# A change to a kernel

A Trainium2 kernel in raw Bass. Each change is traced through the code before it is run; then its result is given, and at the end why.

## The inputs

From the reference program:

~~~python
D_MODEL = 1024
BATCH = 1
SEQ = 128
DEPTH = 2
DEC_BATCH = 1
DEC_SEQ = 512
PAST_LEN = 128
GRID_W = 64
CHUNK = 128
EPS = 1e-6
GMLP_GROUPS = 4
GMLP_W = 256
CONV_W = 256
CONV_K = 31
RET_HEADS = 4
RET_DK = 64
RET_DV = 64
RET_W = RET_HEADS * RET_DV
MLA_HEADS = 4
MLA_Q_LORA = 192
MLA_KV_LORA = 128
MLA_NOPE = 64
MLA_ROPE = 32
MLA_V = 64
MLA_W = MLA_HEADS * MLA_V
MIX_W = GMLP_W + CONV_W + RET_W + MLA_W
ROPE_THETA = 10000.0
N_EXPERTS = 16
EXPERT_FF = 1024
EC_CAPACITY = 2
IN_SIZES = (GMLP_W, GMLP_W, CONV_W, CONV_W, RET_HEADS * RET_DK, RET_HEADS * RET_DK, RET_W, RET_W, RET_W, MLA_Q_LORA, MLA_KV_LORA, MLA_ROPE)
IN_W = sum(IN_SIZES)
F32 = jnp.float32
kernel_name = 'hybrid_prefix_diffusion_trunk'
~~~

The reference program's inputs, by name, type and shape:

~~~text
x_prompt: float32 [1, 128, 1024]
x_sample: float32 [1, 512, 1024]
cache_mla_ckv: float32 [1, 2, 128, 128]
cache_mla_kpe: float32 [1, 2, 128, 32]
state_ret: float32 [1, 2, 2, 4, 64, 64]
c: float32 [1, 1024]
c_ctx: float32 [1024]
w_mod: float32 [2, 1024, 6144]
b_mod: float32 [2, 6144]
norm1_g: float32 [2, 1024]
w_in: float32 [2, 1024, 2656]
sg_norm_g: float32 [2, 256]
sg_w: float32 [2, 4, 128, 128]
sg_b: float32 [2, 4, 128]
conv_w: float32 [2, 31, 256]
conv_b: float32 [2, 256]
conv_ln_g: float32 [2, 256]
conv_ln_b: float32 [2, 256]
conv_pw: float32 [2, 256, 256]
ret_decay_f: float32 [2, 4]
ret_decay_b: float32 [2, 4]
ret_gn_g: float32 [2, 256]
q_norm_g: float32 [2, 192]
w_uq: float32 [2, 192, 384]
kv_norm_g: float32 [2, 128]
w_ukv: float32 [2, 128, 512]
w_out: float32 [2, 1024, 1024]
norm2_g: float32 [2, 1024]
router: float32 [2, 1024, 16]
w_gate: float32 [2, 16, 1024, 1024]
w_up: float32 [2, 16, 1024, 1024]
w_down: float32 [2, 16, 1024, 1024]
final_norm_g: float32 [1024]
~~~

## The kernel

This version passes the check below. Parts that the changes do not touch are left out, as marked.

~~~python
from contextlib import ExitStack
import concourse.bass as bass
from concourse import mybir
import numpy as np
F32 = mybir.dt.float32
U32 = mybir.dt.uint32
ALU = mybir.AluOpType
ACT = mybir.ActivationFunctionType
AX = mybir.AxisListType
P = 128
D = 1024
KD = D // P
DEPTH = 2
TS, TP = 4, 1
NT = TS + TP
CTX = TS
NTOK = NT * P
NKEY = NTOK + P
SAMPLE, PROMPT = TS * P, TP * P
HEADS = 4
GW = 256
# ... lines 22 to 25 left out
CVAL = CROW - 2 * PAD
CPROMPT = SAMPLE + 2 * PAD
QL, KL, ROPE, NOPE, QK = 192, 128, 32, 64, 96
MLA_IN = QL + KL + ROPE
EXPERTS, FF = 16, 1024
KF = FF // P
CAPS, CAPP = 64, 16
HALFW = 512
QW = 256
STRIP = 32
SLOTS = CAPS + STRIP
GROWS = CAPS + CAPP
# ... lines 38 to 46 left out
NSTREAM = 3
# ... lines 48 to 170 left out
LAST = EXPERTS - 1
# ... lines 172 to 181 left out
def spans(sizes):
    out, at = {}, 0
# ... lines 184 to 192 left out
START = 1
class Jobs:
    def __init__(self, jobs, moe, per_expert, done, out, ahead=0):
        self.at = {j: i for i, j in enumerate(jobs)}
# ... lines 197 to 207 left out
    def claim(self, pe, l, job, e=0):
        pe.wait_ge(self.out_sem[self.buf(job)], START + self.half(l, job, e))
    def finish(self, ins):
        ins.then_inc(self.done_sem, 1)
    def wait(self, eng, l, job, e=0):
        eng.wait_ge(self.done_sem, START + self.full(l, job, e) + 1)
    def take(self, ins, job):
        ins.then_inc(self.out_sem[self.buf(job)], 1)
    def taken(self, eng, l, job, e=0):
        eng.wait_ge(self.out_sem[self.buf(job)], START + self.half(l, job, e) + 1)
    def layers_taken(self, eng, l):
        for s in self.out_sem:
            eng.wait_ge(s, START + l * (self.layer // 2) + self.ahead // 2)
    def layers_done(self, eng, l):
        eng.wait_ge(self.done_sem, START + l * self.layer + self.ahead)
    def start(self, eng):
        for s in (self.done_sem, *self.out_sem):
            eng.sem_inc(s, START)
class Chain:
    def __init__(self, eng, sem, per_layer):
        self.eng, self.sem, self.per_layer = eng, sem, per_layer
        self.base, self.n = 0, 0
    def start_layer(self, l, before=0):
# ... lines 231 to 243 left out
def build(nc, io):
    ctx = ExitStack()
    with ctx:
        def sb(name, n):
            return ctx.enter_context(nc.sbuf_tensor(name, [P, n], F32))[:, :]
        def sem(name):
            return ctx.enter_context(nc.semaphore(name))
        def carve(region, at, *dims, parts=(0, P)):
            n = int(np.prod(dims))
            v = region[parts[0]:parts[1], at:at + n]
            names = " ".join(f"d{i}" for i in range(len(dims)))
            return v.rearrange(f"p ({names}) -> p {names}", **{f"d{i}": d for i, d in enumerate(dims)}) if len(dims) > 1 else v
# ... lines 256 to 261 left out
        h_r = sb("ht", KD * NTOK)
# ... lines 263 to 272 left out
        def con(name, *dims, parts=(0, P)):
            return carve(con_r, CAT[name][0], *(dims or (CONSTS[name],)), parts=parts)
        ident, mean_w = con("ident"), con("mean")
# ... lines 276 to 315 left out
        qhT = carve(ring_r, LAT0, HEADS, NTOK, parts=(0, QK))
# ... lines 317 to 351 left out
        g1b = carve(h_r, 0, 2, D)
        qTd = carve(h_r, 2 * D, 2, NG, SAMPLE)
        otmp = carve(h_r, 2 * D, 2, HALFW)
        sret = carve(h_r, 2 * D + 2 * NG * SAMPLE, TS, 2, NG, NOPE)
# ... lines 356 to 362 left out
        moe_at = [0]
        def moe(*dims, parts=(0, P)):
            at = moe_at[0]
            moe_at[0] += int(np.prod(dims))
            assert moe_at[0] <= KD * NTOK
            return carve(h_r, at, *dims, parts=parts)
        g2l, g2q = moe(HALFW), moe(QW)
        ye, yep = moe(HALFW), moe(QW)
        xT = moe(KD, SLOTS)
        HIDDEN0 = moe_at[0]
# ... lines 373 to 385 stand in the diff
        token_no = xn_r[:, CTX * D:CTX * D + SAMPLE]
        last_lat = xn_r[:, CTX * D + SAMPLE:CTX * D + 2 * SAMPLE]
        rows_h = nc.dram_tensor("moe_rows", (NTOK, D), F32, kind="Internal").ap()
        sums_h = nc.dram_tensor("moe_sums", (NTOK + DUMMY, D), F32, kind="Internal").ap()
        psW = ctx.enter_context(nc.psum_tensor("wide", [P, 2, 1024], F32))[:, :, :]
        psT = ctx.enter_context(nc.psum_tensor("turned", [P, 2, 512], F32))[:, :, :]
        psN = ctx.enter_context(nc.psum_tensor("narrow", [P, 2, 512], F32))[:, :, :]
        W = Jobs(W_JOBS, 0, 0, sem("wide_done"), [sem("wide_out0"), sem("wide_out1")])
        T = Jobs(T_JOBS, T_MOE, T_EXPERT, sem("turned_done"), [sem("turned_out0"), sem("turned_out1")])
        N = Jobs(N_JOBS, 0, 0, sem("narrow_done"), [sem("narrow_out0"), sem("narrow_out1")])
        s_consts, s_cond = sem("consts_landed"), sem("cond_landed")
        s_x = [sem(f"x_landed{t}") for t in range(NT)]
# ... lines 398 to 403 stand in the diff
        s_slot = [sem(f"slot_landed{i}") for i in range(RING)]
        s_gu_used, s_dn_used = sem("gateup_used"), sem("down_used")
        s_cond_ready, s_passed = sem("cond_ready"), sem("waits_passed")
        s_dve = sem("vector_step")
        s_mixed = sem("spatial_out")
        s_unit_sq, s_ss, s_rstd, s_xn_act = sem("unit_squares"), sem("squares_added"), sem("rstd_ready"), sem("xn_by_scalar")
# ... lines 410 to 433 left out
        s_silu, s_hm, s_ye, s_yep = sem("silu_ready"), sem("hidden_ready"), sem("latent_rows_out"), sem("context_rows_out")
# ... lines 435 to 437 left out
        def bank(R, job, rows=P):
            return {id(W): psW, id(T): psT, id(N): psN}[id(R)][0:rows, R.buf(job), :]
# ... lines 440 to 443 left out
        def value_parts(j):
            if j == LAST_VALUES:
                dst, n = yT[:, 3 * NG:4 * NG, SAMPLE:NTOK], NG
            else:
                c, t = divmod(j, TS)
                dst, n = yT[:, 3 * NG + c:3 * NG + c + 1, t * P:(t + 1) * P], 1
            o = bank(N, f"pv.{j}")
            return dst, *(o[:, i * n * P:(i + 1) * n * P].rearrange("p (c n) -> p c n", c=n) for i in range(2))
        def sum_job(t, c):
            return COMBINED + 2 * TURNED_TILES.index(t) + c
        def context_part(c, i):
            return bank(T, sum_job(CTX, c))[:, 0:QW] if i == 0 else psW[:, 0, c * HALFW:c * HALFW + QW]
# ... lines 456 to 464 left out
        def _(sp):
            for R, _jobs in RINGS:
                R.start(sp)
            for s in (s_silu, s_hm, s_ye, s_yep):
                sp.sem_inc(s, START)
# ... lines 470 to 472 left out
            for t in range(NT):
                src = io["x_prompt"][0] if t == CTX else io["x_sample"][0, t * P:(t + 1) * P]
                sp.dma_start(x[:, t, :], src).then_inc(s_x[t], 16)
            sp.wait_ge(s_consts, 16)
            def load_head(l, u):
                slot = u - NSTREAM
                sp.wait_ge(s_gu_used, l * EXPERTS * KD + 2 * (slot // 2) + 2)
                settle(sp)
                sp.dma_start(ring[:, slot], mod_part(l, u)).then_inc(s_head[slot], 16)
# ... lines 482 to 489 left out
            def load_unit(l, n):
# ... lines 491 to 498 left out
                if kind == "mod":
                    dst = stream[:, n % NSTREAM].rearrange("p k n -> p (k n)").rearrange("p (k n) -> p k n", k=2)
                    sp.dma_start(dst, mod_part(l, which)).then_inc(s_unit[n % NSTREAM], 16)
# ... lines 502 to 504 left out
                src = {"in": in_h, "out": out_h}[kind][bass.ds(l, 1), :, :, lo:lo + w]
                sp.dma_start(stream[:, n % NSTREAM, :, 0:w], src.rearrange("l p k n -> (l p) k n")).then_inc(s_unit[n % NSTREAM], 16)
            def load_params(l):
                sp.dma_start(par_r[:, NGAIN:], io["params"][bass.ds(l, 1), :, NGAIN:].rearrange("l p n -> (l p) n")).then_inc(s_params, 16)
            def load_gains(l):
                sp.dma_start(par_r[:, 0:NGAIN], io["params"][bass.ds(l, 1), :, 0:NGAIN].rearrange("l p n -> (l p) n")).then_inc(s_gains, 16)
            def load_slot(l, e, slot):
                weights, pair = (io[("w_gate", "w_up")[slot % 2]], slot // 2) if slot < KD else (io["w_down"], slot - KD)
                src = weights[bass.ds(l, 1), bass.ds(e, 1), 2 * P * pair:2 * P * (pair + 1), :]
                sp.dma_start(ring[:, slot].rearrange("p r n -> p (r n)"), src.rearrange("l e (p r) n -> (l e p) (r n)", r=2)).then_inc(s_slot[slot], 16)
            def load_second(l, e, j):
                src = io["w_down"][bass.ds(l, 1), bass.ds(e, 1), 2 * P * j:2 * P * (j + 1), :]
                sp.dma_start(second[:, j].rearrange("p r n -> p (r n)"), src.rearrange("l e (p r) n -> (l e p) (r n)", r=2)).then_inc(s_second[j], 16)
# ... lines 518 to 530 left out
            def layer(l, more):
                for n in range(NSTREAM + 2, NUNIT):
                    load_unit(l, n)
                    if n == UNITS.index(("out", NSTREAM - 1)):
                        T.wait(sp, l, f"ro.{CTX}.1")
                        settle(sp)
                        src = out_h[bass.ds(l, 1), :, :, NSTREAM * GW:(NSTREAM + 1) * GW]
                        sp.dma_start(out3, src.rearrange("l p k n -> (l p) k n")).then_inc(s_out3, 16)
# ... lines 539 to 580 left out
                sp.wait_ge(s_dn_used, (l * EXPERTS + LAST) * 4)
                sp.wait_ge(s_added, 16 * LAST * l + 16 * LAST)
                settle(sp)
                for t in range(NT):
                    if t == CTX:
                        sp.wait_ge(s_ctx_added, 16 * LAST * l + 16 * LAST)
# ... lines 587 to 610 left out
            for t in range(NT):
                sp.wait_ge(s_y[t], 1)
                dst = io["y_prompt"][0] if t == CTX else io["y_sample"][0, t * P:(t + 1) * P]
                sp.dma_start(dst, xn[:, t, :]).then_inc(s_ystored, 16)
            sp.wait_ge(s_ystored, NT * 16)
        @block.tensor
        def _(pe):
# ... lines 618 to 736 left out
            def latents(l):
# ... lines 738 to 744 left out
                rows = [ctxt[:, t, :] for t in range(TS)] + [cache, ctxt[:, CTX, :]]
# ... lines 746 to 911 left out
            def retention(l):
# ... lines 913 to 915 left out
                for t in range(NT):
# ... lines 917 to 919 left out
                    for d in dirs:
                        for c in range(NG):
                            for half in range(2):
                                h = 2 * c + half
                                at = (d * NG + c) * 64
# ... lines 925 to 997 left out
            def tile_logits(l, i):
# ... lines 999 to 1006 left out
                at = t * EXPERTS if s_ else 0
# ... lines 1008 to 1051 left out
            def first_context_gate_up(l):
# ... lines 1053 to 1057 left out
                for k in range(KD):
# ... lines 1059 to 1061 left out
                    for w in range(2):
                        for q in range(4):
                            ins = mm(o[q * STRIP:(q + 1) * STRIP, w * QW:(w + 1) * QW], xT[:, k, CAPS:SLOTS],
                                     gate_up(k, w)[:, q * QW:(q + 1) * QW], start=(k == 0 and w == 0), stop=(k == KD - 1 and w == 1))
                W.finish(ins)
            def turn_first_context_hidden(l):
# ... lines 1068 to 1070 left out
                for j in range(QW // P):
                    ins = nc.tensor.transpose(bank(T, "ht0")[:, j * P:(j + 1) * P], hmp[:, j * P:(j + 1) * P], ident)
                T.finish(ins)
            def first_context_down(l):
                T.taken(pe, l, "ht0")
                N.claim(pe, l, "dn0")
                for k in range(KF):
                    if k % 2 == 0:
                        pe.wait_ge(s_slot[KD + k // 2], (DOWN_FIRST * l + 1) * 16)
                    q_, j = divmod(k, QW // P)
                    for q in range(4):
                        ins = mm(bank(N, "dn0")[q * STRIP:(q + 1) * STRIP, 0:QW], hmpT[:, j, q_ * STRIP:(q_ + 1) * STRIP], ring[:, KD + k // 2, k % 2, q * QW:(q + 1) * QW],
                                 start=(k == 0), stop=(k == KF - 1))
                N.finish(ins)
            def router_bias(l):
# ... lines 1086 to 1093 left out
                for s_ in range(2):
                    ins = mm(bank(N, "bias")[:, s_ * EXPERTS:(s_ + 1) * EXPERTS], ident[0:2, s_:s_ + 1].broadcast_to([2, P]), bias_rows[0:2, :], start=True, stop=True)
                N.finish(ins)
            def choose(l, which):
# ... lines 1098 to 1102 left out
                o = bank(T, "afft.s", 2 * STRIP)
                transposes(l, "afft.s", [(o[:, n * P:(n + 1) * P], aff[:, 2 * n:2 * n + 2, :].rearrange("p a e -> p (a e)")) for n in range(2)])
            def turn_tables(l):
                pe.wait_ge(s_chosen, l + 1)
                T.claim(pe, l, "tables")
                settle(pe)
                o = bank(T, "tables")
# ... lines 1110 to 1116 stand in the diff
                W.claim(pe, l, "g2.s")
                o = bank(W, "g2.s")
                for k in range(KD):
                    ins = nc.tensor.transpose(o[:, k * P:(k + 1) * P], modT[:, 5 * KD + k, 1:2].broadcast_to([P, P]), ident)
                W.finish(ins)
            def prompt_g2(l):
                W.claim(pe, l, "g2.p")
                o = bank(W, "g2.p")
                for j in range(QW // P):
                    for q in range(4):
                        col = modT[:, 5 * KD + q * (QW // P) + j, 0:1].broadcast_to([P, STRIP])
                        ins = mm(o[q * STRIP:(q + 1) * STRIP, j * P:(j + 1) * P], col, ident, start=True, stop=True)
                W.finish(ins)
            def turn_rows_in(l, e, ahead):
                pe.wait_ge(s_rows, (l * EXPERTS + e + ahead) * 16 + 16)
                for i in range(T_EXPERT):
# ... lines 1133 to 1136 left out
                    for k in range(4):
                        ins = nc.tensor.transpose(bank(T, job)[:, k * GROWS:(k + 1) * GROWS], rows[:, (4 * i + k) * P:(4 * i + k + 1) * P], ident[0:GROWS, 0:GROWS])
# ... lines 1139 to 1141 left out
            def latent_gate_up(m, first=False):
                for k in range(KD):
# ... lines 1144 to 1146 left out
                    for w in range(2):
                        for h in range(2):
                            ins = mm(psW[h * 64:(h + 1) * 64, 0, w * HALFW:(w + 1) * HALFW], xT[:, k, 0:CAPS], gate_up(k, w)[:, h * HALFW:(h + 1) * HALFW], start=(k == 0), stop=(k == KD - 1))
# ... lines 1150 to 1153 left out
            def context_gate_up(l, m, first_of_loop=False, turn=False):
                if not first_of_loop:
                    pe.wait_ge(s_hT, hidden_no(l, m - 1, 1))
                for k in range(KD):
                    for w in range(2):
                        for q in range(4):
                            ins = mm(psW[q * STRIP:(q + 1) * STRIP, 1, w * QW:(w + 1) * QW], xT[:, k, CAPS:SLOTS],
                                     gate_up(k, w)[:, q * QW:(q + 1) * QW], start=(k == 0 and w == 0), stop=(k == KD - 1 and w == 1))
# ... lines 1162 to 1167 stand in the diff
                for j in range(n):
                    ins = nc.tensor.transpose(dst[:, j * P:(j + 1) * P], src[:, j * P:(j + 1) * P], ident)
                ins.then_inc(s_turned, 1)
            def down_first(count):
                return lambda k: ring[:, KD + k // 2, k % 2, :], s_slot[KD:RING], count
            def down_second(count):
                return lambda k: second[:, k // 2, k % 2, :], s_second, count
            def latent_down(l, m, down, first=False, turn=False):
                pe.wait_ge(s_hT, hidden_no(l, m, 0, first))
                pe.wait_ge(s_ye, START + m)
                weights, landed, count = down
                for k in range(KF):
                    if k % 2 == 0:
                        pe.wait_ge(landed[k // 2], count * 16)
                    h_, j = divmod(k, HALFW // P)
                    for c in range(2):
                        ins = mm(psN[c * 64:(c + 1) * 64, 0, :], hmT[:, j, h_ * 64:(h_ + 1) * 64], weights(k)[:, c * HALFW:(c + 1) * HALFW], start=(k == 0), stop=(k == KF - 1))
# ... lines 1185 to 1187 left out
                        continue
                    if k == KF - 1:
                        ins.then_inc(s_lat_down, 1)
                    if turn and k == TURN_AFTER:
                        turn_hidden(l, m, 1)
            def context_down(l, m, down, blocks=range(KF)):
                pe.wait_ge(s_hT, hidden_no(l, m, 1))
                pe.wait_ge(s_yep, START + m)
                weights = down[0]
                for k in blocks:
                    q_, j = divmod(k, QW // P)
                    for q in range(4):
                        ins = mm(psW[q * STRIP:(q + 1) * STRIP, 1, HALFW:HALFW + QW], hmpT[:, j, q_ * STRIP:(q_ + 1) * STRIP], weights(k)[:, q * QW:(q + 1) * QW],
# ... lines 1201 to 1206 stand in the diff
                    T.taken(pe, l, i)
                latent_gate_up(m, True)
                turn_rows_in(l, 0, 1)
                turn_hidden(l, m, 0, True)
                N.taken(pe, l, "dn0")
                latent_down(l, m, down_first(DOWN_FIRST * l + 1), first=True)
            def expert(l, e, down, earlier):
                m = l * EXPERTS + e
                for i in range(T_EXPERT):
                    T.taken(pe, l, i, e)
                latent_gate_up(m)
                context_gate_up(l, m, first_of_loop=earlier is None)
                if earlier:
                    context_down(l, m - 1, earlier)
# ... lines 1221 to 1226 stand in the diff
                for i in range(T_EXPERT):
                    T.taken(pe, l, i, LAST)
                latent_gate_up(m)
                context_down(l, m - 1, earlier)
                context_gate_up(l, m, turn=True)
                latent_down(l, m, down, turn=True)
                context_down(l, m, down, range(KF // 2))
                pe.wait_ge(s_ye, START + m + 1)
# ... lines 1235 to 1238 left out
                pe.wait_ge(s_yep, START + m + 1)
                combine_context(l)
            def combine_latent(l, tiles):
                for t in tiles:
                    for c in range(2):
# ... lines 1244 to 1251 left out
                        mm(psW[:, 0, c * HALFW:(c + 1) * HALFW], sel, ye[p, :], start=True, stop=True).then_inc(s_odd_summed, 1)
            def combine_context(l):
# ... lines 1254 to 1256 left out
                for i in range(2):
                    for c in range(2):
                        q = 2 * c + i
                        p = slice(q * STRIP, (q + 1) * STRIP)
                        ins = mm(context_part(c, i), last_con[p, :], yep[p, :], start=True, stop=True)
# ... lines 1262 to 1265 left out
            for l in range(DEPTH):
                unit_no[0] = 0
                pe.wait_ge(s_ye, START + EXPERTS * l)
                for s in STEPS:
                    kind, _, arg = s.partition(":")
                    if kind == "norm1":
                        pe.wait_ge(s_yep, START + EXPERTS * l)
# ... lines 1273 to 1359 left out
        def _(act):
# ... lines 1361 to 1364 left out
            def norm_std(n):
                act.wait_ge(s_ss, n + 1)
                A(std, ss, ACT.Sqrt, scale=1.0 / D, bias=con("eps")).then_inc(s_std, 1)
# ... lines 1368 to 1423 left out
            def decays(l):
                A(lgt[:, 0, :], par("dec"), ACT.Exp, scale=float(np.log(2.0))).then_inc(s_dexp, 1)
# ... lines 1426 to 1458 left out
            def scales_out(l, j):
                dst, _, scales_ = value_parts(j)
                N.wait(act, l, f"pv.{j}")
                A(dst, scales_, ACT.Identity).then_inc(s_scales_out, 1)
# ... lines 1463 to 1473 left out
            for l in range(DEPTH):
                for s in STEPS:
# ... lines 1476 to 1485 left out
                    elif kind == "in":
# ... lines 1487 to 1499 left out
                        elif arg in ("u", "rq", "rk"):
                            dst = dict(u=uT, rq=qT, rk=kT)[arg]
# ... lines 1502 to 1507 left out
                        elif arg == "vg":
                            rows_out(l, "vg", vg)
                            act.wait_ge(s_vss, l + 1)
                            A(vstd, vss, ACT.Sqrt, scale=1.0 / GW, bias=con("eps")).then_inc(s_vstd, 1)
# ... lines 1512 to 1515 left out
                        if arg == "mla":
                            act.wait_ge(s_mss, l + 1)
                            A(mstd[:, 0, :], mss[:, 0, :], ACT.Sqrt, scale=1.0 / QL, bias=con("eps"))
                            A(mstd[:, 1, :], mss[:, 1, :], ACT.Sqrt, scale=1.0 / KL, bias=con("eps")).then_inc(s_mstd, 1)
                    elif kind == "latents":
                        act.wait_ge(s_lat, l + 1)
                        act.dma_start(io["new_ckv"][0, bass.ds(l, 1)].rearrange("l p n -> (l p) n"), ctxt[:, CTX, 0:KL]).then_inc(s_ctx_out, 16)
                        act.dma_start(io["new_kpe"][0, bass.ds(l, 1)].rearrange("l p n -> (l p) n"), ctxt[:, CTX, KL:KL + ROPE]).then_inc(s_ctx_out, 16)
# ... lines 1524 to 1530 left out
                        for i, (lo, hi) in enumerate(((0, 512), (512, NKEY))):
                            src = bank(T, f"kpe.{i}")[NOPE:QK, 0:hi - lo].unsqueeze(1).broadcast_to([ROPE, HEADS, hi - lo])
                            out(T, l, f"kpe.{i}", khT[NOPE:QK, :, lo:hi], src)
                    elif kind == "mla_q":
                        for j, n in enumerate((2, 2, 1)):
                            src = bank(W, f"q.{j}").rearrange("p (t n) -> p t n", t=2)[:, 0:n, 0:HEADS * QK]
# ... lines 1537 to 1570 left out
                    elif kind == "retention":
# ... lines 1572 to 1576 left out
                        for d in range(2):
                            dst = io["new_state"][0, bass.ds(l, 1), d].rearrange("l (c f) k e -> (l f k) c e", f=2)
                            act.dma_start(dst, kvs[:, CTX, d].rearrange("p (c e) -> p c e", c=NG)).then_inc(s_st_out, 16)
                        def ret_std(t):
                            act.wait_ge(s_ovar, l * NT + t + 1)
                            A(rdev[:, t, :], rvar[:, t, :], ACT.Sqrt, scale=1.0 / NOPE, bias=con("eps")).then_inc(s_ostd, 1)
# ... lines 1583 to 1603 left out
                    elif kind == "out":
# ... lines 1605 to 1616 left out
                        def routing(tiles, n):
                            act.wait_ge(s_ss2, n + 1)
                            A(std[:, tiles], ss[:, tiles], ACT.Sqrt, scale=1.0 / D, bias=con("eps")).then_inc(s_std2, 1)
# ... lines 1620 to 1640 left out
                    elif kind == "gu0":
                        W.wait(act, l, "gu0")
                        A(in_chunks(hmp), paired(bank(W, "gu0")[:, 0:QW]), ACT.Silu).then_inc(s_silu, 1)
# ... lines 1644 to 1662 left out
                def silu(m, part, first=False):
                    if part == 0:
# ... lines 1665 to 1668 left out
                        A(in_chunks(hm), paired(psW[:, 0, 0:HALFW]), ACT.Silu).then_inc(s_silu, 1)
                    else:
                        act.wait_ge(s_gu_used, (m + 2) * KD)
                        A(in_chunks(hmp), paired(psW[:, 1, 0:QW]), ACT.Silu).then_inc(s_silu, 1)
                def hidden_out(m, part, first=False):
                    act.wait_ge(s_turned, hidden_no(l, m, part, first))
                    if part == 0:
                        A(hmT.rearrange("p j c -> p (j c)"), psW[:, 0, 0:HALFW], ACT.Identity).then_inc(s_hT, 1)
                    else:
                        A(hmpT.rearrange("p j c -> p (j c)"), psW[:, 1, 0:QW], ACT.Identity).then_inc(s_hT, 1)
# ... lines 1679 to 1698 left out
            for t in range(NT):
# ... lines 1700 to 1702 left out
                A(std[:, t:t + 1], ss_unit[:, t, 0:1], ACT.Sqrt, scale=1.0 / D, bias=con("eps")).then_inc(s_last_std, 1)
# ... lines 1704 to 1707 left out
        def _(dve):
# ... lines 1709 to 1722 left out
            def modulation(l, lo, hi):
                for which, u in mod_steps(lo, hi):
# ... lines 1725 to 1735 left out
                    dst, src = mod_rows[:, g % 2, :], bank(N, job)[:, 0:GW]
# ... lines 1737 to 1742 left out
            def scales(l, dst, sc, gain):
                V.scalar_tensor_tensor(dst, sc, 1.0, gain.unsqueeze(2).broadcast_to([P, KD, 2]), ALU.add, ALU.mult).then_inc(s_scale, 1)
# ... lines 1745 to 1759 left out
            def decays(l):
                dve.wait_ge(s_dexp, l + 1)
                y, u, d, z, ln, lg = (lgt[:, i, :] for i in range(6))
                V.tensor_scalar(u, y, -1.0, 1.0, ALU.mult, ALU.add).then_inc(s_dec, 1)
# ... lines 1764 to 1773 left out
                V.tensor_scalar(kd[:, HEADS:2 * HEADS], lg[:, HEADS:2 * HEADS], con("kpos")[:, 1:2], None, ALU.mult).then_inc(s_lg, 1)
            def latents(l):
# ... lines 1776 to 1779 left out
                V.tensor_reduce(mss[:, 1, :], lat_sq[:, :, QL:QL + KL], AX.X, ALU.add).then_inc(s_mss, 1)
# ... lines 1781 to 1794 left out
                V.tensor_tensor(ctxt[:, :, 0:KL], ctxt[:, :, 0:KL], par("kvg").unsqueeze(1).broadcast_to([P, NT, KL]), ALU.mult).then_inc(s_lat, 1)
            def rotate_queries(l):
# ... lines 1797 to 1799 left out
                shape = [P, TS, HEADS, ROPE // 4]
# ... lines 1801 to 1806 left out
                V.tensor_tensor(q, q, rot_q, ALU.add).then_inc(s_qrot, 1)
# ... lines 1808 to 1813 left out
            def taps(l):
# ... lines 1815 to 1817 left out
                for k in range(TAPS):
                    for c in range(NG):
                        src = glu[:, c, k:k + CVAL]
# ... lines 1821 to 1829 left out
            def spatial_norm(l):
# ... lines 1831 to 1835 left out
                V.tensor_reduce(vss, sq, AX.X, ALU.add).then_inc(s_vss, 1)
                dve.wait_ge(s_vstd, l + 1)
                link(V.reciprocal(vrstd, vstd))
                V.tensor_tensor(vg, vg, vrstd.unsqueeze(2).broadcast_to([P, NT, GW]), ALU.mult).then_inc(s_vn, 1)
# ... lines 1840 to 1849 left out
            def mix_out(l):
# ... lines 1851 to 1853 left out
                for c in range(NG):
                    job = f"mix.{c}"
                    W.wait(dve, l, job)
                    src = bank(W, job)[:, 0:NTOK].rearrange("p (t n) -> p t n", t=NT)
                    dst = yT[:, c, :].rearrange("p (t n) -> p t n", t=NT)
# ... lines 1859 to 1862 left out
            def score_max(l, i):
# ... lines 1864 to 1867 left out
                src = o[:, 0:HEADS * P].rearrange("p (h n) -> p h n", h=HEADS) if h == "ctx" else o[:, 0:NTOK]
# ... lines 1869 to 1878 left out
            def values_out(l, j):
                job = f"pv.{j}"
                N.wait(dve, l, job)
                dst, o, _ = value_parts(j)
# ... lines 1883 to 1924 left out
            def centre(l, t):
# ... lines 1926 to 1928 left out
                V.scalar_tensor_tensor(heads(t), rsums[:, t, :].unsqueeze(2).broadcast_to([P, 8, NOPE]), 1.0 / NOPE, heads(t), ALU.mult, ALU.add).then_inc(s_ocen, 1)
# ... lines 1930 to 1933 left out
            def ret_finish(l, t):
# ... lines 1935 to 1945 left out
                V.tensor_tensor(yct[:, t, :].rearrange("p (c f e) -> p f c e", c=NG, f=2), o[:, :, 0], o[:, :, 1], ALU.add).then_inc(s_yc, 1)
# ... lines 1947 to 1966 left out
            def residual(l, i, half):
# ... lines 1968 to 1983 left out
                V.tensor_tensor(x[:, t, c], x[:, t, c], otmp[:, half], ALU.add).then_inc(s_res, 1)
# ... lines 1985 to 1992 left out
            def route_weights(l):
                rt = par("router", KD, EXPERTS)[:, :, 0:EXPERTS]
                dve.wait_ge(s_scale, 3 * l + 2)
                for s_ in range(2):
                    ins = V.tensor_tensor(routed[:, s_], rt, A2[:, :, s_:s_ + 1].broadcast_to([P, KD, EXPERTS]), ALU.mult)
                ins.then_inc(s_routed, 1)
            def affinity(l, which):
                tiles, sides, job, last = ((slice(CTX, NT), [CTX], "lg.p", 0), (slice(0, TS), range(TS), "lg.s", NT - 1))[which]
                n, width = 2 * l + which, len(sides)
                if which == 0:
                    V.memset(aff[:, :, EXPERTS:STRIP], 0.0)
                dve.wait_ge(s_unit_sq, 2 * (l * NT + last) + 2)
                V.tensor_reduce(ss[:, tiles], ss_unit[:, tiles, 0:2], AX.X, ALU.add).then_inc(s_ss2, 1)
# ... lines 2006 to 2010 left out
                for k, t in enumerate(sides):
                    ins = V.scalar_tensor_tensor(aff[:, AFF_AT[t], 0:EXPERTS], bank(N, job)[:, k * EXPERTS:(k + 1) * EXPERTS], rstd[:, t:t + 1], bias[:, which, :], ALU.mult, ALU.add)
# ... lines 2013 to 2015 left out
                def each(v):
                    return v[:, tiles].unsqueeze(2).broadcast_to([P, width, EXPERTS])
# ... lines 2018 to 2020 left out
                link(V.tensor_reduce(asum[:, tiles], a, AX.X, ALU.add))
                link(V.reciprocal(arec[:, tiles], asum[:, tiles]))
                V.tensor_tensor(a, a, each(arec), ALU.mult).then_inc(s_aff, 1)
            def merge_halves():
                V.tensor_copy(picks[:, 0], found[0:EXPERTS, 0:CAPS])
                V.tensor_copy(other[:, 0, ::-1], found[STRIP:STRIP + EXPERTS, 0:CAPS])
                link(V.tensor_copy(other[:, 1, ::-1], values[STRIP:STRIP + EXPERTS, 0:CAPS]))
                V.tensor_tensor(picks[:, 1], values[0:EXPERTS, 0:CAPS], other[:, 1], ALU.is_ge)
                link(V.scalar_tensor_tensor(picks[:, 0], picks[:, 0], -float(HALF_TOK), other[:, 0], ALU.add, ALU.subtract))
                link(V.tensor_tensor(picks[:, 0], picks[:, 0], picks[:, 1], ALU.mult))
                V.scalar_tensor_tensor(picks[:, 0], picks[:, 0], float(HALF_TOK), other[:, 0], ALU.add, ALU.add)
                link(V.tensor_tensor(picks[:, 1], values[0:EXPERTS, 0:CAPS], other[:, 1], ALU.max))
            def choose(l, which):
                for job, lo, hi, at, cap, n in ((("afft.s", 0, HALF_TOK, 0, CAPS, 2 * STRIP), ("afft.p", HALF_TOK, HALF_TOK + PROMPT, CAPS, CAPP, EXPERTS))[which],):
                    w = work[0:n, lo:hi]
# ... lines 2036 to 2038 left out
                    for r in range(cap // 8):
                        c = slice(at + 8 * r, at + 8 * r + 8)
# ... lines 2041 to 2043 left out
                        V.max_index(found[0:n, c], values[0:n, c], w)
                        link(V.match_replace(w, values[0:n, c], w, -1.0))
                if which:
                    V.tensor_copy(prompt_row[0:2, :], found[0:2, CAPS:GROWS]).then_inc(s_prompt_row, 1)
                    return
                dve.wait_ge(s_zeros, l + 1)
                V.tensor_copy(spread[:, CAPS:GROWS], found[0:EXPERTS, CAPS:GROWS])
                merge_halves()
                V.tensor_copy(spread[:, 0:CAPS], picks[:, 0])
                for j, (sample, src) in enumerate(((picks[:, 0], found[0:EXPERTS]), (picks[:, 1], values[0:EXPERTS]))):
# ... lines 2054 to 2066 stand in the diff
            def prompt_mask(l):
                T.wait(dve, l, "sel.b")
                T.take(V.tensor_scalar(prompt_sel, bank(T, "sel.b")[:, 0:CAPP], con("kpos")[:, 1:2], rstd[:, CTX:CTX + 1], ALU.is_equal, ALU.mult), "sel.b")
            def prompt_slots(l):
                T.wait(dve, l, "sel.x")
                dst, shape = xT[:, :, CAPS:GROWS], [P, KD, CAPP]
                T.take(V.tensor_tensor(dst, bank(T, "sel.x")[:, 0:KD * CAPP].rearrange("p (k s) -> p k s", k=KD), A2p[:, :, 0:1].broadcast_to(shape), ALU.mult), "sel.x")
                T.taken(dve, l, "sel.x")
                V.tensor_tensor(dst, dst, shift2p[:, :, 0:1].broadcast_to(shape), ALU.add).then_inc(s_prompt_x, 1)
            def first_context_hidden(l):
                dve.wait_ge(s_silu, START + 2 * l * EXPERTS + 1)
                W.take(V.tensor_tensor(in_chunks(hmp), in_chunks(hmp), paired(bank(W, "gu0")[:, QW:2 * QW]), ALU.mult), "gu0")
# ... lines 2079 to 2085 stand in the diff
            def hidden(m, i, first=False):
                h, up = ((hm, psW[:, 0, HALFW:2 * HALFW]), (hmp, psW[:, 1, QW:2 * QW]))[i]
                dve.wait_ge(s_silu, START + 2 * m + i + 1 + first)
                V.tensor_tensor(in_chunks(h), in_chunks(h), paired(up), ALU.mult).then_inc(s_hm, 1)
            def gathered(l, e, ahead):
                job = ahead * T_EXPERT + 1
                T.wait(dve, l, job, e)
                for k in range(4):
                    for s_, lo, n in ((1, 0, CAPS), (0, CAPS, CAPP))[:1 + ahead]:
                        ins = V.tensor_scalar(xT[:, 4 + k, lo:lo + n], bank(T, job)[:, k * GROWS + lo:k * GROWS + lo + n],
                                              A2p[:, 4 + k, s_:s_ + 1], shift2p[:, 4 + k, s_:s_ + 1], ALU.mult, ALU.add)
                T.take(ins, job)
            def rows_out(l, e, first=False):
                m = l * EXPERTS + e
                if first:
                    dve.wait_ge(s_dn_used, 4 * m + 4)
                else:
                    dve.wait_ge(s_lat_down, m - l)
                if l or not first:
                    dve.wait_ge(s_added, 16 * (LAST * l + e))
                V.scalar_tensor_tensor(ye, psN[:, 0, :], slot_gates[:, 0, bass.ds(e, 1)], g2l, ALU.mult, ALU.mult).then_inc(s_ye, 1)
# ... lines 2107 to 2114 stand in the diff
                hidden(m, 1)
# ... lines 2116 to 2126 stand in the diff
                V.tensor_scalar(last_con, token_no[:, 0:PROMPT], last_places[:, 1:2], None, ALU.is_equal).then_inc(s_last, 1)
                rows_out(l, LAST)
                context_rows_out(l, LAST)
            def combined(l, t):
                dve.wait_ge(s_x[t], 16 * l + 32)
                if t not in TURNED_TILES:
                    dve.wait_ge(s_odd_summed, 4 * l + t + 1)
                    V.tensor_tensor(x[:, t, :], x[:, t, :], psW[:, 0, :], ALU.add).then_inc(s_odd_added, 1)
                    dve.wait_ge(s_odd_added, 2 * l + (t + 1) // 2)
                    return
                if t < TS:
                    T.wait(dve, l, sum_job(t, 1))
                    xs = x[:, t, :].rearrange("p (c n) -> p c n", c=2)
                    V.tensor_tensor(xs, xs, psT, ALU.add).then_inc(s_even_added, 1)
# ... lines 2141 to 2144 left out
                for c in range(2):
                    job = sum_job(t, c)
                    xs = x[:, t, c * HALFW:(c + 1) * HALFW]
                    T.wait(dve, l, job)
                    for i in range(2):
                        part = xs[:, i * QW:(i + 1) * QW]
                        ins = V.tensor_tensor(part, part, context_part(c, i), ALU.add)
# ... lines 2152 to 2260 left out
        def _(pool):
            Q = nc.gpsimd
            with pool.Fori(0, DEPTH) as l:
                W.wait(pool, l, "mla_a.s")
                settle(pool)
                for c in range(NG):
                    for lo, n in ((0, PAD), (PAD + SAMPLE, 2 * PAD), (CROW - PAD, PAD)):
                        ins = Q.memset(glu[:, c, lo:lo + n], 0.0)
# ... lines 2269 to 2271 left out
                for d in range(2):
                    Q.tensor_tensor(qTd[:, d].rearrange("p c (t n) -> p c t n", t=TS), qT[:, :, 0:SAMPLE].rearrange("p c (t n) -> p c t n", t=TS),
                                    qdec[:, d].unsqueeze(2).broadcast_to([P, NG, TS, P]), ALU.mult).then_inc(s_qtd, 1)
# ... lines 2275 to 2278 left out
                for d in range(2):
                    Q.tensor_tensor(kdk[:, d].rearrange("p t (h n) -> p t h n", h=HEADS), ktok.rearrange("p t (h n) -> p t h n", h=HEADS),
                                    kd[:, d * HEADS:(d + 1) * HEADS].unsqueeze(1).unsqueeze(3).broadcast_to([P, NT, HEADS, NOPE]), ALU.mult).then_inc(s_kdk, 1)
                for j in ("rgf.s", "rgf.p", "rgb.s", "rgb.p"):
                    W.taken(pool, l, j)
                for t in range(POOL_TILES):
                    pool.wait_ge(s_oscaled, l * POOL_TILES + t + 1)
                    o = otok[:, t, :].rearrange("p (f d c e) -> p f d c e", f=2, d=2, c=NG)
                    for d in range(2):
                        Q.tensor_tensor(o[:, :, d], o[:, :, d], gates[:, d, t, :].rearrange("p (c f e) -> p f c e", c=NG, f=2), ALU.mult).then_inc(s_gated, 1)
                    pool.wait_ge(s_gated, 2 * POOL_TILES * l + 2 * t + 2)
                    Q.tensor_tensor(yct[:, t, :].rearrange("p (c f e) -> p f c e", c=NG, f=2), o[:, :, 0], o[:, :, 1], ALU.add).then_inc(s_yc, 1)
                N.wait(pool, l, "lg.s")
                settle(pool)
                Q.memset(xT[:, :, GROWS:SLOTS], 0.0)
                Q.memset(spread[:, GROWS:GROWS + 4 * P], 0.0).then_inc(s_zeros, 1)
# ... lines 2295 to 2301 stand in the diff
                settle(pool)
                gather(0)
                Q.iota(token_no, [[1, SAMPLE]], base=0, channel_multiplier=0, allow_small_or_imprecise_dtypes=True).then_inc(s_token_no, 1)
# ... lines 2305 to 2313 stand in the diff
                for e in range(LAST):
                    if e + 2 < EXPERTS:
# ... lines 2316 to 2323 stand in the diff
                add_context(LAST - 1)
_OUT_SHAPES = (("y_prompt", (1, PROMPT, D)), ("y_sample", (1, SAMPLE, D)), ("new_ckv", (1, DEPTH, P, KL)),
               ("new_kpe", (1, DEPTH, P, ROPE)), ("new_state", (1, DEPTH, 2, HEADS, NOPE, NOPE)))
_BIG = ("x_prompt", "x_sample", "w_mod", "w_in", "w_out", "w_gate", "w_up", "w_down")
def _constants():
    c = np.zeros((P, NCONST), np.float32)
    def put(name, v):
        lo, hi = CAT[name]
        c[:, lo:hi] = np.asarray(v, np.float32).reshape(-1, hi - lo)
    j, i = np.arange(P)[:, None], np.arange(P)[None, :]
    put("ident", np.eye(P))
    put("mean", np.full((P, P), 1.0 / GW))
    put("expo", np.concatenate([np.maximum(i - j, 0), np.maximum(j - i, 0)], 1))
    put("mask", np.concatenate([i >= j, j >= i], 1) * float(NOPE) ** -0.5)
    put("qpos", np.concatenate([np.tile(i + 1, (P, 1)), np.tile(P - i, (P, 1))], 1))
    put("kpos", np.concatenate([P - 1 - j, j], 1))
    tok = np.arange(SAMPLE)
    inv = (np.float32(10000.0) ** (-np.arange(0, ROPE // 2, 2, dtype=np.float32) / np.float32(ROPE // 2))).astype(np.float32)
    ra, ca = ((v.astype(np.float32)[:, None] * inv) for v in (tok // 64, tok % 64))
    ang = np.concatenate([ra, ra, ca, ca], 1).reshape(TS, P, ROPE).transpose(1, 0, 2)
    sign = np.repeat(np.array([-1.0, 1.0, -1.0, 1.0], np.float32), ROPE // 4)
    put("cos", np.cos(ang))
# ... lines 2346 to 2352 stand in the diff
def _params(a):
    out = np.zeros((DEPTH, P, NPARAM), np.float32)
    def put(name, v, rows=slice(0, P), cols=None):
        lo, hi = PAT[name]
        lo, hi = (lo, hi) if cols is None else (lo + cols[0], lo + cols[1])
        out[:, rows, lo:hi] = v.reshape(DEPTH, -1, hi - lo)
    def columns(v):
        return v.reshape(DEPTH, -1, P).transpose(0, 2, 1)
    def everywhere(v):
        return np.repeat(v.reshape(DEPTH, 1, -1), P, axis=1)
    def paired_columns(v):
        return v.reshape(DEPTH, -1, P, 2).transpose(0, 2, 1, 3)
    put("n2p", paired_columns(a["norm2_g"]))
    put("bmodp", paired_columns(a["b_mod"][:, 3 * D:5 * D]))
    for name, key in (("n1g", "norm1_g"), ("n2g", "norm2_g"), ("bmod", "b_mod"), ("sgg", "sg_norm_g"), ("convb", "conv_b"),
                      ("lng", "conv_ln_g"), ("lnb", "conv_ln_b"), ("gng", "ret_gn_g")):
        put(name, columns(a[key]))
    rt = np.zeros((DEPTH, P, KD, EXPERTS), np.float32)
    rt[..., 0:EXPERTS] = a["router"].reshape(DEPTH, KD, P, EXPERTS).transpose(0, 2, 1, 3)
    put("router", rt)
    df, db = a["ret_decay_f"], a["ret_decay_b"]
    put("dec", everywhere(df), cols=(0, 4))
    put("dec", everywhere(db), cols=(4, 8))
    for half in range(2):
        rows = slice(64 * half, 64 * half + 64)
        put("dec", everywhere(df[:, half::2])[:, :64], rows, (8, 10))
        put("dec", everywhere(db[:, half::2])[:, :64], rows, (10, 12))
        put("sgb", everywhere(a["sg_b"][:, half::2])[:, :64], rows)
    put("convw", a["conv_w"].reshape(DEPTH, TAPS, NG, P).transpose(0, 3, 2, 1))
    put("sgw", a["sg_w"].transpose(0, 3, 1, 2))
    put("pw", a["conv_pw"].reshape(DEPTH, NG, P, GW).transpose(0, 2, 1, 3))
    put("qg", everywhere(a["q_norm_g"]))
    put("kvg", everywhere(a["kv_norm_g"]))
    put("wuq", a["w_uq"][:, 0:P], cols=(0, HEADS * QK))
    put("wuq", a["w_uq"][:, P:QL], slice(0, QL - P), (HEADS * QK, 2 * HEADS * QK))
    put("wukv", a["w_ukv"])
    put("cache", a["cache_mla_ckv"][0], cols=(0, KL))
    put("cache", a["cache_mla_kpe"][0], cols=(KL, KL + ROPE))
    put("s0", a["state_ret"][0].reshape(DEPTH, 2, NG, P, NOPE).transpose(0, 3, 1, 2, 4))
    return out
def kernel(**inputs):
    import concourse.bacc as bacc
    from concourse.bass_utils import run_bass_kernel_spmd
    a = {k: np.ascontiguousarray(v) for k, v in inputs.items()}
    arrays = {k: a[k] for k in _BIG}
    cond = np.zeros((P, KD, STRIP), np.float32)
    cond[:, :, 0:2] = np.stack([a["c_ctx"], a["c"][0]]).reshape(2, KD, P).transpose(2, 1, 0)
    arrays["cond"] = cond.reshape(P, KD * STRIP)
# ... lines 2401 to 2403 left out
    io = {k: nc.dram_tensor(k, v.shape, F32, kind="ExternalInput").ap() for k, v in arrays.items()}
    for name, shape in _OUT_SHAPES:
        io[name] = nc.dram_tensor(name, shape, F32, kind="ExternalOutput").ap()
# ... lines 2407 to 2409 left out
~~~

## The check

Each version is built for the chip and then run in the instruction-level simulator with its race detector on. The run must end, and the outputs must be finite and agree with the reference within bounds. A version can fail by a data race, a semaphore race, a deadlock, NaN or inf, wrong values, a read of memory that it has not written, or a refusal by the build. The simulator fills memory that was never written with NaN and refuses most reads of bytes that still belong to an earlier tile.

## Change 1, to the kernel above

~~~diff
--- before.py
+++ after.py
@@ -373,13 +373,14 @@
         hm, hmp = moe(HALFW), moe(QW)
         HIDDENT0 = moe_at[0]
         hmT, hmpT = moe(HALFW // P, P), moe(QW // P, P)
-        spread = carve(h_r, HIDDENT0, GROWS + 4 * P, parts=(0, EXPERTS))
+        spread = carve(h_r, HIDDENT0, GROWS + 4 * P + 4 * CAPP, parts=(0, EXPERTS))
         tables = moe(3 * EXPERTS).bitcast(U32).rearrange("p (a e) -> p a e", a=3)
         slot_gates = moe(2, EXPERTS)
         values = moe(GROWS, parts=(0, 2 * STRIP))
         found = moe(GROWS, parts=(0, 2 * STRIP)).bitcast(U32)
         aff = moe(NT, STRIP)
         work = moe(HALF_TOK + PROMPT, parts=(0, 2 * STRIP))
+        dense_yep = work[:, 0:QW]
         picks, other = (moe(2, CAPS, parts=(0, EXPERTS)) for _ in range(2))
         rows = xn_r[0:GROWS, 3 * D:4 * D]
         last_places, last_con = moe(2), moe(PROMPT)
@@ -398,6 +399,7 @@
         s_head = [sem(f"head_unit_landed{u}") for u in range(NSTREAM, MOD_FIRST)]
         s_x_kept, s_rows_kept = sem("x_stored"), sem("rows_stored")
         s_rows, s_added, s_ctx_added = sem("expert_rows_landed"), sem("latent_rows_added"), sem("context_rows_added")
+        s_squeezed, s_dense_yep = sem("context_rows_squeezed"), sem("squeezed_rows_out")
         s_second = [sem(f"second_down_landed{j}") for j in range(4)]
         s_params, s_gains, s_mod = sem("params_landed"), sem("gains_landed"), sem("mod_units_done")
         s_unit = [sem(f"unit_landed{i}") for i in range(NSTREAM)]
@@ -1110,7 +1112,8 @@
                 eye = ident[0:EXPERTS, 0:EXPERTS]
                 nc.tensor.transpose(o[0:GROWS, 0:EXPERTS], spread[:, 0:GROWS], eye)
                 for j in range(4):
-                    ins = nc.tensor.transpose(o[:, (j + 1) * EXPERTS:(j + 2) * EXPERTS], spread[:, GROWS + j * P:GROWS + (j + 1) * P], eye)
+                    nc.tensor.transpose(o[:, (j + 1) * EXPERTS:(j + 2) * EXPERTS], spread[:, GROWS + j * P:GROWS + (j + 1) * P], eye)
+                ins = nc.tensor.transpose(o[0:4 * CAPP, 5 * EXPERTS:6 * EXPERTS], spread[:, GROWS + 4 * P:], eye)
                 T.finish(ins)
             def sample_g2(l):
                 N.taken(pe, l, "modc.5")
@@ -1162,6 +1165,7 @@
                     ins.then_inc(s_gu_used, 1)
                     if turn and k == TURN_AFTER:
                         turn_hidden(l, m, 0)
+                        squeeze(l, LAST - 1)
             def turn_hidden(l, m, part, first=False):
                 src, dst, n = ((hm, psW[:, 0, 0:HALFW], HALFW // P), (hmp, psW[:, 1, 0:QW], QW // P))[part]
                 pe.wait_ge(s_hm, START + hidden_no(l, m, part, first))
@@ -1201,6 +1205,12 @@
                                  start=(k == 0), stop=(k == KF - 1))
                     if k % 2:
                         ins.then_inc(s_dn_used, 1)
+            def squeeze(l, e):
+                pe.wait_ge(s_yep, START + l * EXPERTS + e + 1)
+                if l or not isinstance(e, int) or e:
+                    pe.wait_ge(s_dense_yep, LAST * l + e)
+                real = ident.rearrange("p (q s) -> p q s", s=STRIP)[:, :, 0:CAPP]
+                mm(psW[0:4 * CAPP, 1, HALFW + QW:HALFW + 2 * QW], real, yep, start=True, stop=True).then_inc(s_squeezed, 1)
             def first_expert(l):
                 m = l * EXPERTS
                 for i in range(T_EXPERT):
@@ -1221,6 +1231,7 @@
                 turn_hidden(l, m, 0)
                 turn_rows_in(l, e, 1)
                 turn_hidden(l, m, 1)
+                squeeze(l, e - 1)
                 latent_down(l, m, down)
             def last_expert(l, down, earlier):
                 m = l * EXPERTS + LAST
@@ -2054,13 +2065,14 @@
                     lat, con_ = (spread[:, GROWS + (2 * j + i) * P:GROWS + (2 * j + i + 1) * P] for i in range(2))
                     V.tensor_copy(lat.rearrange("e (c s) -> e c s", c=2), sample.unsqueeze(1).broadcast_to([EXPERTS, 2, CAPS]))
                     ins = V.tensor_copy(con_.rearrange("e (q s) -> e q s", q=4)[:, :, 0:CAPP], src[:, CAPS:GROWS].unsqueeze(1).broadcast_to([EXPERTS, 4, CAPP]))
+                ins = V.tensor_copy(spread[:, GROWS + 4 * P:].rearrange("e (q s) -> e q s", q=4), found[0:EXPERTS, CAPS:GROWS].unsqueeze(1).broadcast_to([EXPERTS, 4, CAPP]))
                 ins.then_inc(s_chosen, 1)
             def make_tables(l):
                 T.wait(dve, l, "tables")
                 o = bank(T, "tables")
                 V.tensor_scalar(tables[0:GROWS, 0], o[0:GROWS, 0:EXPERTS], con("rows")[0:GROWS, 0:1], None, ALU.add)
-                for j, step in ((1, 2.0), (2, 4.0)):
-                    V.tensor_scalar(tables[:, j], o[:, j * EXPERTS:(j + 1) * EXPERTS], step, con("rows")[:, j:j + 1], ALU.mult, ALU.add)
+                for j, step, at, n in ((1, 2.0, 1, P), (2, 4.0, 5, 4 * CAPP)):
+                    V.tensor_scalar(tables[0:n, j], o[0:n, at * EXPERTS:(at + 1) * EXPERTS], step, con("rows")[0:n, j:j + 1], ALU.mult, ALU.add)
                 V.tensor_copy(last_places, o[:, EXPERTS:3 * EXPERTS].rearrange("p (a e) -> p a e", a=2)[:, :, LAST])
                 T.take(V.tensor_copy(slot_gates, o[:, 3 * EXPERTS:5 * EXPERTS].rearrange("p (a e) -> p a e", a=2)), "tables")
                 T.taken(dve, l, "tables")
@@ -2079,7 +2091,7 @@
             def first_context_rows(l):
                 N.wait(dve, l, "dn0")
                 if l:
-                    dve.wait_ge(s_ctx_added, 16 * LAST * l)
+                    dve.wait_ge(s_squeezed, LAST * l)
                 V.scalar_tensor_tensor(yep, bank(N, "dn0")[:, 0:QW], slot_gates[:, 1, 0:1], g2q, ALU.mult, ALU.mult).then_inc(s_yep, 1)
                 dve.wait_ge(s_yep, START + l * EXPERTS + 1)
                 dve.sem_inc(N.out_sem[N.buf("dn0")], 1)
@@ -2107,8 +2119,13 @@
             def context_rows_out(l, e):
                 m = l * EXPERTS + e
                 dve.wait_ge(s_dn_used, 4 * m + 4)
-                dve.wait_ge(s_ctx_added, 16 * (LAST * l + e))
+                dve.wait_ge(s_squeezed, LAST * l + e)
                 V.scalar_tensor_tensor(yep, psW[:, 1, HALFW:HALFW + QW], slot_gates[:, 1, bass.ds(e, 1)], g2q, ALU.mult, ALU.mult).then_inc(s_yep, 1)
+            def squeezed_out(l, e):
+                dve.wait_ge(s_squeezed, LAST * l + e + 1)
+                if l or not isinstance(e, int) or e:
+                    dve.wait_ge(s_ctx_added, 16 * (LAST * l + e))
+                V.tensor_copy(dense_yep, psW[0:4 * CAPP, 1, HALFW + QW:HALFW + 2 * QW]).then_inc(s_dense_yep, 1)
             def expert(l, e, earlier=True):
                 m = l * EXPERTS + e
                 hidden(m, 0)
@@ -2116,11 +2133,13 @@
                 if earlier:
                     context_rows_out(l, e - 1)
                 gathered(l, e, 1)
+                squeezed_out(l, e - 1)
                 rows_out(l, e)
             def last_expert(l):
                 m = l * EXPERTS + LAST
                 hidden(m, 0)
                 context_rows_out(l, LAST - 1)
+                squeezed_out(l, LAST - 1)
                 hidden(m, 1)
                 dve.wait_ge(s_token_no, l + 1)
                 V.tensor_scalar(last_lat, token_no, last_places[:, 0:1], None, ALU.is_equal)
@@ -2295,7 +2314,7 @@
                 def gather(e):
                     Q.indirect_dma_start(rows, None, rows_h, bass.IndirectOffsetOnAxis(tables[0:GROWS, 0, e:e + 1], 0)).then_inc(s_rows, 16)
                 def add(dst, src, j, e, added):
-                    Q.indirect_dma_start(dst, bass.IndirectOffsetOnAxis(tables[:, j, e:e + 1], 0), src, None, compute_op=ALU.add).then_inc(added, 16)
+                    Q.indirect_dma_start(dst, bass.IndirectOffsetOnAxis(tables[0:src.shape[0], j, e:e + 1], 0), src, None, compute_op=ALU.add).then_inc(added, 16)
                 halves, quarters = (sums_h.rearrange("t (a n) -> (t a) n", n=w) for w in (HALFW, QW))
                 pool.wait_ge(s_rows_kept, 16 * NT * l + 16 * NT)
                 T.taken(pool, l, "tables")
@@ -2305,9 +2324,9 @@
                 pool.wait_ge(s_x_kept, NT * 16 * l + NT * 16)
                 settle(pool)
                 def add_context(e):
-                    pool.wait_ge(s_yep, START + l * EXPERTS + e + 1)
+                    pool.wait_ge(s_dense_yep, LAST * l + e + 1)
                     settle(pool)
-                    add(quarters, yep, 2, e, s_ctx_added)
+                    add(quarters, dense_yep, 2, e, s_ctx_added)
                 T.wait(pool, l, 1)
                 settle(pool)
                 gather(1)
@@ -2316,8 +2335,8 @@
                         T.wait(pool, l, T_EXPERT * (e + 1) + 1)
                         settle(pool)
                         gather(e + 2)
-                    if e != 1:
-                        add_context(max(e - 1, 0))
+                    if e:
+                        add_context(e - 1)
                     pool.wait_ge(s_ye, START + l * EXPERTS + e + 1)
                     settle(pool)
                     add(halves, ye, 1, e, s_added)
@@ -2346,7 +2365,7 @@
     put("sin", np.sin(ang) * sign)
     p = np.arange(P)
     q, slot = p // STRIP, p % STRIP
-    put("rows", np.stack([SAMPLE * (p >= CAPS), p // CAPS, q + 4 * np.where(slot < CAPP, SAMPLE, NTOK + slot - CAPP)], 1))
+    put("rows", np.stack([SAMPLE * (p >= CAPS), p // CAPS, p // CAPP + 4 * SAMPLE], 1))
     put("strips", np.stack([p == STRIP * q_ + c_ for q_ in range(PARTS) for c_ in range(2)], 1))
     put("eps", np.full((P, 1), EPS))
     return c
~~~

### Trace

1. Hunks in order.
 - `spread` grows by 4*16 = 64 columns over hmT/hmpT. `dense_yep` is `work[:, 0:QW]`, 64 partitions by 256.
 - New semaphores `s_squeezed` and `s_dense_yep`.
 - `turn_tables`: a sixth transpose into `o[0:64, 80:96]`.
 - `context_gate_up` with `turn`: `squeeze(l, LAST - 1)`.
 - `squeeze`: PE writes `psW[0:64, 1, 768:1024]` from `yep` through columns of `ident`.
 - `expert` (PE): `squeeze(l, e - 1)` before `latent_down`.
 - `choose`: a copy fills the new `spread` columns. `make_tables`: table 2 has 64 rows.
 - `first_context_rows` and `context_rows_out` wait on `s_squeezed` instead of `s_ctx_added`.
 - `squeezed_out`: DVE copies PSUM to `dense_yep`; called in both DVE expert bodies.
 - Pool: offsets sliced to the source rows; `add_context` uses `dense_yep`; it is called for every e ≥ 1.
 - Constant `rows` column 2 becomes `p // CAPP + 4 * SAMPLE`.

2. Space. `spread` is 80 + 512 + 64 = 656 columns; hmT and hmpT hold 512 + 256 = 768. The old 592 already reached into hmpT, and the last old copy (`con_` for j=1, columns 464..592) was on the same DVE queue. The new 64 columns are wholly written by `V.tensor_copy(spread[:, GROWS + 4 * P:]...)`, 4 by 16, before `s_chosen`, so no zeroing is needed. `moe_at` does not move.

3. Indices. `found[0:EXPERTS, CAPS:GROWS]` is U32 going to F32, the same source as the old j=0 context copy. After the transpose, row p = 16q+s holds slot s. Table 2 is 4*index + p//16 + 2048, which is quarter q of token 512+index, as before for real slots. Only 64 rows are written, and `tables[0:src.shape[0], ...]` reads 64 for `dense_yep` and 128 of table 1 for `ye`. The transpose output ends at column 96 of 512. These close.

4. Squeeze arithmetic. `real` has 4*16 = 64 stationary columns over 128 partitions; `yep` is 256 moving columns; the output is 64 partitions within one bank. Could padding rows of `yep` be NaN? `xT[:, :, GROWS:SLOTS]` and the padding of `spread` are memset to 0.0, so those rows stay finite. Row 16q+s equals `yep` row 32q+s. Values close.

5. Counts per layer. PE squeezes for e-1 = 0..13 in `expert`, then 14 in the last: 15. DVE `squeezed_out` runs 15 times. Pool skips e=0, adds 0..13 at e=1..14, then `add_context(LAST - 1)`: 15, so `s_ctx_added` still grows by 240. For l=1, e=0: `squeeze` waits `s_dense_yep` 15, and `squeezed_out` waits `s_ctx_added` 240. Both are reachable. Only one context add is in flight, because the next waits for a fresh `dense_yep`, so the DMA count is unambiguous.

6. Deadlock? At e=5, PE does `turn_hidden(l, m, 1)` and then waits `s_yep` for row block 4. DVE gives it in `context_rows_out(l, 4)`, which needs `s_dn_used` 4m (PE's `context_down(m-1)`, already issued) and `s_squeezed` 4 (blocks 0..3). DVE then does `gathered`, and `squeezed_out(4)` needs `s_ctx_added` for blocks 0..3. Pool adds block 3 at its trip 4, before waiting for `ye` of 4. In the last expert, `squeeze(14)` stands inside `context_gate_up`, after `context_down(m-1)`; DVE's `context_rows_out(14)` stands after `hidden(m, 0)`, which PE's preceding `turn_hidden` already required. No cycle.

7. Does the lost wait on `s_ctx_added` expose `dense_yep`? `work` begins at 4240 in `h_r`, so the next layer's h tiles overlap it. Block 14's add may now outlive `context_rows_out(l, LAST)`. However, SP waits `s_ctx_added` 240(l+1) before the `s_x[CTX]` load, and `combined(l, CTX)` waits for that load. `norm_std` then takes `A(std, ss, ...)` over all tiles at once. As far as the printed lines go, h is formed after that, though some norm1 lines are left out. Between blocks, `squeezed_out` waits for the previous add.

8. Accumulation bits. `squeeze` has start=True in the bank holding `psW[:, 1, 512:768]`. The PSUM page of the Trainium skill says such a matmul clears the bits of the whole 2 KiB bank in its quadrants. Is a `context_down` group open there? In `expert` the whole of `context_down(m-1)` precedes it, and its result has been read because of the `s_yep` wait. In the last expert `context_down(m)` starts later, while the open `context_gate_up` group is in columns 0:512, another bank. This closes.

9. Bank sharing in the other direction. The reader is `V.tensor_copy(dense_yep, psW[0:4 * CAPP, 1, HALFW + QW:HALFW + 2 * QW])`: columns 768:1024, quadrants 0 and 1 of the bank. The next PE writer there is `context_down`, columns 512:768, all quadrants. Does PE wait for that read? Take e=5. PE issues `squeeze(4)`, `latent_down(m)`, then expert 6: `T.taken(pe, l, i, 6)`, `latent_gate_up(m+1)`, `context_gate_up(l, m+1)`, `context_down(l, m)`.

10. The waits on that path, besides those of `latent_down` on `s_hT, hidden_no(l, m, 0)` and on its landed weights:
 - `s_ye, START + m` in `latent_down(m)`: `rows_out` of expert 4, before `squeezed_out(4)` on DVE.
 - `T.taken` for expert 6: DVE's part is `gathered(l, 5, 1)`, which stands just before `squeezed_out(l, 4)`.
 - `s_hT, hidden_no(l, m, 1)`: from `hidden(m, 1)`, earlier still.
 - `s_yep, START + m`: `context_rows_out(l, 4)`, also earlier on DVE.
 - The weight waits inside `latent_gate_up` are partly left out; the printed ones are landing semaphores.
 
 None is signalled by `squeezed_out(4)` or anything after it. Only `squeeze(5)` waits on `s_dense_yep`, and it comes after `context_down(m)`.

11. Is there hidden help through Pool? `squeezed_out(4)` itself waits for a DMA add (`s_ctx_added`), so it can be held arbitrarily while PE goes on. No printed PE wait before `context_down(m)` rests on block 4's add. The last expert's first `context_down(l, m - 1)` has the same gap towards `squeezed_out(13)`. By contrast, its second `context_down(m)` is ordered: `hidden(m, 1)` follows `squeezed_out(14)` on DVE's in-order queue.

12. Consequence. The columns are disjoint, so bytes do not overlap, but the PSUM page says a TensorE write and a VectorE read in one bank and quadrant collide even at disjoint columns, and that the guard must be per bank. On a usual schedule `latent_down` and two gate/up passes separate the two, so an actual coincidence is unlikely; the fault is the missing ordering.

13. Weighing. Indices, counts, initial contents, accumulation and waits close. The one open point is the unordered PE write and DVE read in the bank of `psW[:, 1, 512:1024]`, a PSUM bank conflict. A pass stays plausible; the forecast is a data race.

Verdict before the run: it fails with a data race (chance of passing: 42 in 100).

### Result

The version was refused by the build.

~~~text
AssertionError: matmul: the stationary operand (lhsT) lowers to [[1294, 128], [32, 4], [1, 16]], which must be a [K, M] pattern with exactly one free dimension (got 3 dims including the partition dim); slice or rearrange lhsT so its free dims merge (the compiler back end: "RHS AP can only have one free dimension")
  line 618, in build: @block.tensor
  line 1364, in _: expert(l, 1, down_first(first_ + 2), None)
  line 1234, in expert: squeeze(l, e - 1)
  line 1213, in squeeze: mm(psW[0:4 * CAPP, 1, HALFW + QW:HALFW + 2 * QW], real, yep, start=True, stop=True).then_inc(s_squeezed, 1)
~~~

## Trying a fix

The build refuses the stationary operand of `squeeze`. `real` takes the first `CAPP` = 16 of every `STRIP` = 32 columns of `ident`, so it lowers to [32, 4], [1, 16]: two free dims, where one is allowed. No single step reaches those 64 columns, and four 16-column products would start at partitions that are not multiples of 32. The selector can instead stand packed in SBUF. `aff` is 128 partitions wide and its transposes end before `make_tables`, so its first 64 columns can hold it; DVE copies it there each layer, ahead of the `s_yep` counts that `squeeze` awaits. Steps 9 to 11 name another gap: `context_down` writes the bank that `squeezed_out` reads. It needs a wait on `s_dense_yep` of `LAST * l + e`, which is `m - l`.

~~~diff
--- before.py
+++ after.py
@@ -382,4 +382,5 @@
         work = moe(HALF_TOK + PROMPT, parts=(0, 2 * STRIP))
         dense_yep = work[:, 0:QW]
+        real = aff[:, 0:2, :].rearrange("p a e -> p (a e)")
         picks, other = (moe(2, CAPS, parts=(0, EXPERTS)) for _ in range(2))
         rows = xn_r[0:GROWS, 3 * D:4 * D]
@@ -1198,4 +1199,5 @@
                 pe.wait_ge(s_hT, hidden_no(l, m, 1))
                 pe.wait_ge(s_yep, START + m)
+                pe.wait_ge(s_dense_yep, m - l)
                 weights = down[0]
                 for k in blocks:
@@ -1210,5 +1212,4 @@
                 if l or not isinstance(e, int) or e:
                     pe.wait_ge(s_dense_yep, LAST * l + e)
-                real = ident.rearrange("p (q s) -> p q s", s=STRIP)[:, :, 0:CAPP]
                 mm(psW[0:4 * CAPP, 1, HALFW + QW:HALFW + 2 * QW], real, yep, start=True, stop=True).then_inc(s_squeezed, 1)
             def first_expert(l):
@@ -2075,4 +2076,5 @@
                     V.tensor_scalar(tables[0:n, j], o[0:n, at * EXPERTS:(at + 1) * EXPERTS], step, con("rows")[0:n, j:j + 1], ALU.mult, ALU.add)
                 V.tensor_copy(last_places, o[:, EXPERTS:3 * EXPERTS].rearrange("p (a e) -> p a e", a=2)[:, :, LAST])
+                V.tensor_copy(real.rearrange("p (q s) -> p q s", q=4), ident.rearrange("p (q s) -> p q s", s=STRIP)[:, :, 0:CAPP])
                 T.take(V.tensor_copy(slot_gates, o[:, 3 * EXPERTS:5 * EXPERTS].rearrange("p (a e) -> p a e", a=2)), "tables")
                 T.taken(dve, l, "tables")
~~~

The packed `real` is 64 adjacent columns, so the stationary operand has one free dim. `moe_at` stays as it was. The new PE wait asks only for earlier blocks: `squeezed_out` of block e-1 needs the add of block e-2, which Pool issues before it awaits later rows, so no cycle appears. The remaining risks are a left-out late reader of `aff`, the last add overlapping the next layer, and a second build limit that the refusal hid. A pass is somewhat likelier than not. Chance of passing: 66 in 100.

The patched version passed the check.

The pass confirms that the packed `real` removes the build's refusal; the patched version was not run on a chip. Of the four starts 0, 16, 32 and 48, only 16 and 48 are "not multiples of 32". That the prompt side's transposes of `aff` end before `make_tables` rests on left-out lines. The patch cures the fault and keeps the squeeze. No run tested the wait in `context_down` alone; it gives up the overlap of that product with `squeezed_out`.

## Why change 1 failed

A plain matmul's stationary operand (no DoubleRow) must lower to exactly one free dimension; the rule comes from the message. Two free dims like these, each of more than one element, merge only where the outer step equals the inner count times the inner step. Before the change no matmul took its stationary operand from columns that no single step reaches, as far as the printed lines show. The bank wait is a separate matter, which this message does not bear on.

On a chip. The build refuses this version, so no program exists and nothing reaches a chip.

The trace in hindsight. Step 4 went wrong. It wrote "`real` has 4*16 = 64 stationary columns over 128 partitions" and counted the columns without forming their steps, so legality as a stationary operand was assumed. No step asked what shape a stationary operand may take.

The race of steps 9 to 12 was not run, since the build stopped first. The patched version does not have it: for PE's `context_down` of block 5 in layer 0, `m - l` is 5, met only after `squeezed_out` of block 4. On the printed lines the missing order is real, but no run shows whether the check would have reported it, and it could not be the first failure. Step 13 ranked no build check at all.

To carry over. When a change passes a sliced, rearranged view as a matmul's stationary operand, write out its [step, count] pairs and check that the free dims merge into one; counting the columns is not enough.
